# A change to a kernel

A Trainium2 kernel in raw Bass. Each change is traced through the code before it is run; then its result is given, and at the end why.

## The inputs

From the reference program:

~~~python
D_MODEL = 1024
BATCH = 1
SEQ = 512
DEPTH = 2
GRID_W = 64
CTX_LEN = 256
EPS = 1e-6
N_BRANCH = 4
BR_W = 512
CONV_K = 31
RET_HEADS = 4
RET_DIM = BR_W // RET_HEADS
MLSTM_HEADS = 4
MLSTM_DIM = BR_W // MLSTM_HEADS
MLSTM_CONV_K = 3
MLSTM_GATES = 4 * MLSTM_HEADS
ATTN_HEADS = 8
ATTN_KV_HEADS = 2
ATTN_DIM = BR_W // ATTN_HEADS
WINDOW = 128
BLOCK = 128
CHUNK = 128
ROPE_BASE = 10000.0
NEG_INIT = -1e30
PEER_HEADS = 8
PEER_KEYS = 128
PEER_EXPERTS = PEER_KEYS * PEER_KEYS
PEER_QDIM = 256
PEER_TOPK = 16
PEER_TOKENS = 128
CONV_IN = 2 * BR_W
RET_IN = 4 * BR_W
MLSTM_IN = 4 * BR_W + MLSTM_GATES
ATTN_IN = ATTN_HEADS * ATTN_DIM + 2 * ATTN_KV_HEADS * ATTN_DIM
GATE_IN = N_BRANCH * D_MODEL
IN_SPLITS = (CONV_IN, RET_IN, MLSTM_IN, ATTN_IN, GATE_IN)
P_IN = CONV_IN + RET_IN + MLSTM_IN + ATTN_IN + GATE_IN
kernel_name = "hybrid_gated_dit_peer_block"
~~~

The reference program's inputs, by name, type and shape:

~~~text
x: float32 [1, 512, 1024]
c: float32 [1, 1024]
ctx: float32 [1, 256, 1024]
c_ctx: float32 [1024]
mod_w: float32 [2, 1024, 6144]
mod_b: float32 [2, 6144]
norm1_g: float32 [2, 1024]
norm2_g: float32 [2, 1024]
w_in: float32 [2, 1024, 10000]
conv_w: float32 [2, 31, 512]
conv_b: float32 [2, 512]
conv_ln_g: float32 [2, 512]
conv_ln_b: float32 [2, 512]
ret_decay: float32 [2, 2, 4]
mlstm_conv_w: float32 [2, 3, 1024]
mlstm_conv_b: float32 [2, 1024]
mlstm_gate_b: float32 [2, 4, 4]
attn_sink: float32 [2, 8]
w_branch: float32 [2, 4, 512, 1024]
w_out: float32 [2, 1024, 1024]
peer_wq: float32 [2, 1024, 2048]
peer_keys: float32 [2, 2, 128, 128]
peer_u: float32 [2, 16384, 1024]
peer_v: float32 [2, 16384, 1024]
final_g: float32 [1024]
~~~

## The kernel

This version passes the check below. Parts that the changes do not touch are left out, as marked.

~~~python
from contextlib import ExitStack
import numpy as np
import concourse.bass as bass
from concourse import mybir
P = 128
D = 1024
KD = D // P
CTX, LAT = 256, 512
TOK = CTX + LAT
NB = TOK // P
CB = CTX // P
DEPTH = 2
GRID_W = 64
BR = 512
BB = BR // P
# ... lines 16 to 19 left out
NEG = -1e30
HEADS, TOPK, KEYS = 8, 16, 128
EXPERTS = KEYS * KEYS
SLOTS = HEADS * TOPK
NSCORE = 2 * HEADS * KEYS
P_IN = 10000
C_CONV_A, C_CONV_G = 0, 512
C_RQ, C_RK, C_RV, C_RG = 1024, 1536, 2048, 2560
C_MQ, C_MK, C_MV, C_MO, C_MG = 3072, 3584, 4096, 4608, 5120
C_AQ, C_AK = 5136, 5648
# ... lines 30 to 35 stand in the diff
URING, VRING, DRING = 8, 8, 8
F32 = mybir.dt.float32
U32 = mybir.dt.uint32
ALU = mybir.AluOpType
ACT = mybir.ActivationFunctionType
AX = mybir.AxisListType.X
SEG_CTX, SEG_LAT = (0, CTX), (CTX, LAT)
def out_segs(l):
    return [SEG_CTX, SEG_LAT] if l < DEPTH - 1 else [SEG_LAT]
def out_blocks(l):
    return list(range(NB)) if l < DEPTH - 1 else list(range(CB, NB))
ALL_SEGS = [SEG_CTX, SEG_LAT]
CONST = {}
def const_table():
    parts, at = [], 0
    def put(name, a):
# ... lines 52 to 54 left out
        parts.append(a)
# ... lines 56 to 85 left out
    return np.concatenate(parts, axis=1)
# ... lines 87 to 118 left out
class Flow:
# ... lines 120 to 127 left out
    def done(self, ins, sem, step=None, by=1):
        ins.then_inc(self.sem(sem), by)
# ... lines 130 to 133 left out
    def at(self, *step):
        sem, value = self.known[step] if self.known else ("first_building", 1)
        return self.sem(sem), value
    def mark(self, step, sem):
        self.sem(sem)
        self.marks[step] = (sem, self.count[sem])
def build(nc, ins, out, known):
    ctx = ExitStack()
    with ctx:
        fl = Flow(nc, ctx, known)
        at = fl.at
# ... lines 145 to 153 left out
        YS = take(4 * BB * TOK)
        HT = take(KD * TOK)
        WR = take(RING * KD * W)
# ... lines 157 to 168 left out
        WRr = WR.rearrange("p (r n) -> p r n", r=RING)
# ... lines 170 to 181 left out
        SIL = small(KD * 2)
# ... lines 183 to 191 left out
        def work(*sizes):
            at, got = 0, []
            for n in sizes:
                got.append(WK[:, at:at + n])
                at += n
            assert at <= WKN, (at, WKN)
            return got
# ... lines 199 to 214 left out
        def mlstm_work():
# ... lines 216 to 221 left out
            return dict(Q=blocks4(q), K=blocks4(k), V=blocks4(v_, NB), pad=blocks4(pad, 2),
                        C=[a.rearrange("p (x h e) -> p x h e", x=2, h=NH) for a in (c_, c2)],
                        N=[blocks4(a, 2) for a in (n_, n2)], cols=blocks4(cols, NB),
                        m0=m0, bc=blocks4(bc, 2), em=bc[:, 0:TOK], gw=blocks4(bc[:, TOK:TOK + KD * P], KD),
# ... lines 226 to 229 left out
        def attn_work():
            q, k, v_, raw, s_, p_, pt, y = work(BB * TOK, TOK, NB * P, 2 * LAT, 2 * 5 * P, 2 * 5 * P, 2 * 5 * P, 2 * BR)
            return dict(Q=blocks4(q), K=k, V=blocks4(v_, NB), raw=blocks4(raw, 2), S=blocks4(s_, 2), P=blocks4(p_, 2),
                        PT=blocks4(pt, 2), Y=blocks4(y, 2))
        def merge_work():
            gs, prd, _, acc, ga, tmp = work(4 * LAT, LAT, NB * D - 5 * LAT, KD * TOK, 2 * D, 2 * W)
            return blocks4(acc, KD), blocks4(gs, 4), prd, ga, tmp
        def out_work():
            y = [YS[:, x * D:(x + 1) * D] for x in range(6)]
            return WK[:, 0:NB * D].rearrange("p (b d) -> p b d", b=NB), YS[:, 0:2 * D], YS[:, 2 * D:4 * D], y[4], y[5]
        def peer_work():
            (h2, ga, hb, iu, iv, gb, dots, ac, w_, dg, inx, gnx, s_, sv, si, sif, cand, cand2, cv, ci, cu, cf, i1, i2,
             ce, cs) = work(NB * D, 2 * D, D, SLOTS, SLOTS, SLOTS, SLOTS, SLOTS, SLOTS, DRING * P, SLOTS, SLOTS,
                            NSCORE, 256, 256, 256, 256, 256, SLOTS, SLOTS, SLOTS, SLOTS, SLOTS, SLOTS, SLOTS, HEADS)
            ring = [YS[:, x * D:(x + 1) * D] for x in range(12)] + [HT[:, x * D:(x + 1) * D] for x in range(4)]
# ... lines 245 to 250 left out
                        ci=blocks4(ci.bitcast(U32), HEADS), cu=cu.bitcast(U32), cf=cf, i1=i1, i2=i2,
                        ce=blocks4(ce, HEADS), csum=cs)
        w_in = ins["w_in"]
        modr = ins["mod_rows"]
        rowsd = ins["mlstm_rows"]
        def w_view(a, k):
            return a.rearrange("(k p) n -> p k n", p=P)
        PLAN = []
        def plan(name, parts):
            PLAN.append((name, parts))
        def whole(src, k=KD):
            return [(lambda w: w[:, 0:k * W].rearrange("p (k n) -> p k n", k=k), src)]
        for l in range(DEPTH):
            for c in range(6 * D // W):
                plan(("mod", l, c), whole(w_view(ins["mod_w"][l], KD)[:, :, c * W:(c + 1) * W]))
        for l in range(DEPTH):
            v = w_view(w_in[l], KD)
            def cols(c0):
                return whole(v[:, :, c0:c0 + W])
            for h in range(2):
                plan(("conv_g", l, h), cols(C_CONV_G + h * W))
                plan(("conv_a", l, h), cols(C_CONV_A + h * W))
            for tag, c0 in (("rk", C_RK), ("rv", C_RV), ("rq", C_RQ), ("rg", C_RG),
                            ("mgate", None), ("mq", C_MQ), ("mk", C_MK), ("mv", C_MV), ("mo", C_MO)):
                if tag == "mgate":
                    plan((tag, l, 0), [(lambda w: w[:, 0:KD * 16].rearrange("p (k n) -> p k n", k=KD),
                                        v[:, :, C_MG:C_MG + 16])])
                    continue
                for h in range(2):
                    plan((tag, l, h), cols(c0 + h * W))
            plan(("akv", l, 0), cols(C_AK))
            for h in range(2):
                plan(("aq", l, h), [
                    ((lambda w, b=b, g=g: w[:, 0:KD * W].rearrange("p (k n) -> p k n", k=KD)
                      [:, :, b * P + g * AD:b * P + (g + 1) * AD]),
                     v[:, :, C_AQ + (g * 4 + 2 * h + b) * AD:C_AQ + (g * 4 + 2 * h + b + 1) * AD])
                    for b in range(2) for g in range(2)])
            for j in range(D // W):
                for i in range(4):
                    plan(("gate", l, j, i), cols(C_GATE + i * D + j * W))
                    plan(("branch", l, j, i), whole(w_view(ins["w_branch"][l, i], BB)[:, :, j * W:(j + 1) * W], BB))
            for j in range(D // W):
                plan(("out", l, j), whole(w_view(ins["w_out"][l], KD)[:, :, j * W:(j + 1) * W]))
            for part in range(2):
# ... lines 295 to 300 stand in the diff
                                             "peer")]
        stage_names.append("final")
        ENG = ("tensor", "vector", "scalar", "gpsimd")
        class Engine:
            def __init__(self, eng, name):
                self.eng, self.name, self.sem, self.first = eng, name, None, True
            def stage(self, s):
                if self.sem is not None:
                    self.finish()
                n = stage_names.index(s)
# ... lines 311 to 324 left out
            def step(self, *step):
                fl.count[self.sem] += 1
                if step:
                    fl.marks[step] = (self.sem, fl.count[self.sem])
                return fl.sem(self.sem), 1
# ... lines 330 to 334 left out
            def step(self):
                self.n += 1
                return fl.sem("route_steps"), 1
# ... lines 338 to 343 left out
        def bank_of(name):
            return banks[banks_of[name]]
        @block.tensor
        def _(eng):
            pe = Engine(eng, "tensor")
            mm = nc.tensor.matmul
            def bank(name):
                g = len(order)
                order.append(name)
                banks_of[name] = g % BANKS
                if g >= BANKS:
                    eng.wait_ge(*at("read", order[g - BANKS]))
                return banks[g % BANKS]
            def weight(name, k=KD):
                n = SLOT[name]
                eng.wait_ge(*at("loaded", name))
                return WRr[:, n % RING, 0:k * W].rearrange("p (k n) -> p k n", k=k)
            def used(name):
                fl.mark(("used", name), pe.sem)
            def project(tag, l, h, segs):
                w = weight((tag, l, h))
                for m in range(2):
                    for t0, n in segs:
                        b = bank((tag, l, 2 * h + m, t0))
                        for k in range(KD):
                            i = mm(b[:, 0:n], w[:, k, m * P:(m + 1) * P], HTk[:, k, t0:t0 + n],
                                   start=(k == 0), stop=(k == KD - 1))
                        i.then_inc(*pe.step("full", (tag, l, 2 * h + m, t0)))
                used((tag, l, h))
            def project_tok(tag, l, h, c0, n):
                w = weight((tag, l, h))
                for t in range(NB):
                    b = bank((tag + "_tok", l, h, t))
                    for k in range(KD):
                        i = mm(b[:, 0:n], HTk[:, k, t * P:(t + 1) * P], w[:, k, c0:c0 + n],
                               start=(k == 0), stop=(k == KD - 1))
                    i.then_inc(*pe.step("full", (tag + "_tok", l, h, t)))
            def rotate(tag, l, ms, perm, src):
                for m in ms:
                    b = bank((tag + "_rot", l, m))
                    eng.wait_ge(*at(tag + "_raw", l, m))
                    mm(b[:, :], const(perm), src(m), start=True, stop=True).then_inc(*pe.step("full", (tag + "_rot", l, m)))
            def norm_sums(tag, l, groups, y, sq, mean):
                for what, src in (("mean", y), ("var", sq)):
                    for t0, n in out_segs(l):
                        for g, blocks in enumerate(groups):
                            b = bank((tag, what, l, g, t0))
                            eng.wait_ge(*at(tag + "_" + what, l, g, t0))
                            for j, m in enumerate(blocks):
                                i = mm(b[:, 0:n], const(mean), src(m, t0, n), start=(j == 0), stop=(j == len(blocks) - 1))
                            i.then_inc(*pe.step("full", (tag, what, l, g, t0)))
            pe.stage("mod")
# ... lines 396 to 408 stand in the diff
                for t in range(NB):
                    for half in range(2):
                        b = bank(("xT", l, t, half))
                        eng.wait_ge(*at("xn", l, t))
                        for k in range(4):
                            i = nc.tensor.transpose(b[:, k * P:(k + 1) * P],
                                                    xn[t % 2][:, (half * 4 + k) * P:(half * 4 + k + 1) * P], ident)
                        i.then_inc(*pe.step("full", ("xT", l, t, half)))
                pe.stage(("ret", l))
                R = ret_work()
                CP, Y, SG, SQ, RS = conv_work()
# ... lines 420 to 425 left out
                for h in range(2):
                    project_tok("rv", l, h, 0, W)
                    used(("rv", l, h))
# ... lines 429 to 433 left out
                for c in range(NB):
                    b = bank(("rkT", l, c))
# ... lines 436 to 439 left out
                for d, chunks in ((0, scan_order(0)), (1, scan_order(1))):
                    for c in chunks[:-1]:
                        b = bank(("rS", l, d, c))
                        eng.wait_ge(*at("rkd", l, d, c))
                        for h in range(NH):
                            i = mm(b[:, h * P:(h + 1) * P], R["kd"][:, h, :], R["V"][:, c, h * P:(h + 1) * P],
# ... lines 446 to 469 left out
                M = mlstm_work()
# ... lines 471 to 538 left out
                A = attn_work()
# ... lines 540 to 620 left out
                def transposed(t):
                    for half in range(2):
# ... lines 623 to 627 left out
                        i.then_inc(*pe.step("full", ("hT", l, t, half)))
# ... lines 629 to 661 left out
                for b0, nb, base in peer_calls(l):
                    with eng.Fori(0, nb) as i:
                        for n in range(SLOTS):
# ... lines 665 to 668 left out
                            mm(banks[6][:, :], G["diag"][:, n % DRING, :], G["v"][n % VRING][:, 0:512],
                               start=(n == 0), stop=(n == SLOTS - 1))
                            mm(banks[7][:, :], G["diag"][:, n % DRING, :], G["v"][n % VRING][:, 512:1024],
# ... lines 672 to 675 left out
        def _(eng):
# ... lines 677 to 686 left out
                        fl.mark(("read", (tag, "mean", l, g, t0)), dv.sem)
# ... lines 688 to 697 left out
            def rope(tag, l, nb, cos, sin, raw, dst, between=lambda m: None):
                for m in range(nb):
                    eng.wait_ge(*at("full", (tag + "_rot", l, m)))
                    b = bank_of((tag + "_rot", l, m))
                    v.tensor_tensor(dst(m), raw(m), const(cos), ALU.mult).then_inc(*dv.step())
                    eng.wait_ge(*dv.latest())
                    v.tensor_tensor(raw(m), b[:, :], const(sin), ALU.mult).then_inc(*dv.step("read", (tag + "_rot", l, m)))
                    eng.wait_ge(*dv.latest())
                    v.tensor_tensor(dst(m), dst(m), raw(m), ALU.add).then_inc(*dv.step(tag + "_roped", l, m))
                    eng.wait_ge(*dv.latest())
# ... lines 708 to 723 stand in the diff
                xn = work(D, D)
                eng.wait_ge(*at("layer", l))
                for s in range(2):
                    v.scalar_tensor_tensor(SC1[:, s * KD:(s + 1) * KD], SC1[:, s * KD:(s + 1) * KD], 1.0,
                                                 par("n1g"), ALU.add, ALU.mult).then_inc(*dv.step())
                    eng.wait_ge(*dv.latest())
                fl.mark(("sc1", l), dv.sem)
                v.scalar_tensor_tensor(T8[0], LG, -1.0, LG, ALU.mult, ALU.max).then_inc(*dv.step("rabs", l))
                eng.wait_ge(*dv.latest())
# ... lines 733 to 737 left out
                for t in range(NB):
                    eng.wait_ge(*at("ssq", l, t))
                    v.tensor_scalar(RSQ[:, t:t + 1], SSQ[:, t:t + 1], 1.0 / D, EPS, ALU.mult, ALU.add).then_inc(*dv.step())
# ... lines 741 to 751 left out
                    for k in range(4):
                        kk = 4 + k
                        i = v.tensor_scalar(HTk[:, kk, t * P:(t + 1) * P], b[:, k * P:(k + 1) * P],
                                            SC1[:, s * KD + kk:s * KD + kk + 1], SH1[:, s * KD + kk:s * KD + kk + 1],
                                            ALU.mult, ALU.add)
                        i.then_inc(*dv.step())
                    fl.mark(("read", ("xT", l, t, 1)), dv.sem)
                dv.stage(("ret", l))
                R = ret_work()
                CP, Y, SG, SQ, RS = conv_work()
# ... lines 762 to 772 left out
                            v.tensor_tensor(CP[:, 2 * h + m, o:o + n], b[:, 0:n], SG[:, m, t0:t0 + n], ALU.mult).then_inc(*dv.step("read", ("conv_a", l, 2 * h + m, t0)))
                            eng.wait_ge(*dv.latest())
                    fl.mark(("conv_glu", l, h), dv.sem)
                def taps(h, t0, n):
                    cw, cb = par("conv_w"), par("conv_b")
                    o = pad_at(t0) - TAPS // 2
                    for j in range(TAPS):
                        for m in (2 * h, 2 * h + 1):
                            dst = Y[:, m, t0:t0 + n]
                            src = CP[:, m, o + j:o + j + n]
                            tap = cw[:, m * TAPS + j:m * TAPS + j + 1]
                            if j == 0:
                                v.tensor_scalar(dst, src, tap, cb[:, m:m + 1], ALU.mult, ALU.add).then_inc(*dv.step())
                            else:
                                eng.wait_ge(*dv.latest(1))
                                v.scalar_tensor_tensor(dst, src, tap, dst, ALU.mult, ALU.add).then_inc(*dv.step())
# ... lines 789 to 792 left out
                for h in range(NH):
# ... lines 794 to 798 left out
                    v.tensor_tensor(R["dec"][:, h, :], R["dec"][:, h, :], R["dtmp"][:, h, :], ALU.add).then_inc(*dv.step())
# ... lines 800 to 823 left out
                    v.tensor_copy(YSb[:, BB:2 * BB, c * P:(c + 1) * P], blocks4(b[:, :])).then_inc(*dv.step("read", ("ro", l, c)))
                    eng.wait_ge(*dv.latest())
                prev = None
                for d in range(2):
                    chunks = scan_order(d)
                    for n_, c in enumerate(chunks[:-1]):
                        if prev:
                            eng.wait_ge(*at("full", prev))
                        v.tensor_tensor(R["kd"], R["kt"][:, c, :].rearrange("p (h j) -> p h j", h=NH),
                                              KDEC[:, d * 4:d * 4 + 4].unsqueeze(2).to_broadcast([P, NH, P]), ALU.mult).then_inc(*dv.step("rkd", l, d, c))
# ... lines 834 to 839 left out
                            v.tensor_copy(new.rearrange("p h e -> p (h e)"), b[:, :]).then_inc(*dv.step("read", prev))
                            eng.wait_ge(*dv.latest())
                        else:
# ... lines 843 to 846 left out
                            v.tensor_tensor(new.rearrange("p h e -> p (h e)"), new.rearrange("p h e -> p (h e)"),
                                                 b[:, :], ALU.add).then_inc(*dv.step("read", prev))
# ... lines 849 to 876 left out
                M = mlstm_work()
                v.memset(M["gw"], 0.0).then_inc(*dv.step())
                eng.wait_ge(*dv.latest())
                eng.wait_ge(*at("loaded", ("mgate", l, 0)))
                src = WRr[:, SLOT[("mgate", l, 0)] % RING, 0:KD * 16].rearrange("p (k n) -> p k n", k=KD)
                for qd, kind in enumerate((0, 2, 1, 3)):
                    v.tensor_copy(M["gw"][:, :, 32 * qd:32 * qd + 4], src[:, :, 4 * kind:4 * kind + 4]).then_inc(*dv.step())
                fl.mark(("gw", l), dv.sem)
                fl.mark(("used", ("mgate", l, 0)), dv.sem)
                eng.wait_ge(*at("gate_bias", l))
                I, F_, B, A_, MM, MT, WP, EM, T = (M[x] for x in ("i", "f", "b", "a", "m", "mt", "wp", "em", "t"))
                for t0, n in ALL_SEGS:
                    eng.wait_ge(*at("full", ("mgate", l, t0)))
                    b = bank_of(("mgate", l, t0))
                    v.tensor_scalar(I[0:64, t0:t0 + n], b[0:64, 0:n], GB[0:64, 0:1], None, ALU.add).then_inc(*dv.step())
                    eng.wait_ge(*dv.latest())
                    v.tensor_scalar(F_[0:64, t0:t0 + n], b[64:128, 0:n], GB[64:128, 1:2], None, ALU.add).then_inc(*dv.step("read", ("mgate", l, t0)))
# ... lines 894 to 901 left out
                for d in range(2):
                    q = slice(32 * d, 32 * d + 32)
                    for c in range(NB):
                        s = chunk_slice(d, c)
                        v.tensor_tensor_scan(B[q, s], const("ones")[q, :], F_[q, s], 0.0, ALU.mult, ALU.add).then_inc(*dv.step())
# ... lines 907 to 912 left out
                for d in range(2):
                    q = slice(32 * d, 32 * d + 32)
                    for n_, c in enumerate(scan_order(d)):
# ... lines 916 to 920 left out
                        if n_ < NB - 1:
                            v.tensor_tensor(m0[q, n_ + 1:n_ + 2], MM[q, e:e + 1], B[q, e:e + 1], ALU.add).then_inc(*dv.step())
# ... lines 923 to 927 left out
                v.tensor_tensor(MT[0:64, :], B[0:64, :], MM[0:64, :], ALU.add).then_inc(*dv.step("mrowlogs", l))
# ... lines 929 to 932 left out
                for x, (tag, m) in enumerate(order_qk):
                    cw, cb = par("mconv_w"), par("mconv_b")
                    ch = m + (BB if tag == "mk" else 0)
                    for t0, n in (out_segs(l) if tag == "mq" else ALL_SEGS):
                        o = mpad_at(t0) - 1
                        pad = M["pad"][:, x % 2, :]
                        dst = M["Q" if tag == "mq" else "K"][:, m, t0:t0 + n]
                        eng.wait_ge(*at("mpad", l, tag, m, t0))
                        v.tensor_scalar(dst, pad[:, o:o + n], cw[:, 3 * ch:3 * ch + 1], cb[:, ch:ch + 1],
                                              ALU.mult, ALU.add).then_inc(*dv.step())
                        eng.wait_ge(*dv.latest())
                        for j in (1, 2):
                            v.scalar_tensor_tensor(dst, pad[:, o + j:o + j + n], cw[:, 3 * ch + j:3 * ch + j + 1],
                                                         dst, ALU.mult, ALU.add).then_inc(*dv.step())
# ... lines 947 to 964 left out
                for n_ in range(NB):
# ... lines 966 to 994 left out
                    for d, c in turn:
                        if n_ < NB - 1:
# ... lines 997 to 1001 left out
                                v.tensor_copy(flat(new), b[:, :]).then_inc(*dv.step("read", ("mC", l, d, c)))
                                eng.wait_ge(*at("full", ("mn", l, d, c)))
                                b = bank_of(("mn", l, d, c))
                                v.tensor_copy(nn, b[:, 0:4]).then_inc(*dv.step("read", ("mn", l, d, c)))
                            else:
# ... lines 1007 to 1009 left out
                                v.tensor_tensor(new, old, dec.to_broadcast([P, NH, P]), ALU.mult).then_inc(*dv.step())
# ... lines 1011 to 1014 left out
                                v.tensor_tensor(flat(new), flat(new), b[:, :], ALU.add).then_inc(*dv.step("read", ("mC", l, d, c)))
                                eng.wait_ge(*at("full", ("mn", l, d, c)))
                                b = bank_of(("mn", l, d, c))
                                v.tensor_tensor(nn, nn, b[:, 0:4], ALU.add).then_inc(*dv.step("read", ("mn", l, d, c)))
                    for d, c in turn:
                        bc, den = M["bc"][:, d, :], M["den"][d]
                        if c in out_blocks(l):
# ... lines 1022 to 1025 left out
                            v.tensor_tensor(den, b[:, :], den, ALU.max).then_inc(*dv.step("read", ("mden", l, d, c)))
# ... lines 1027 to 1033 left out
                                v.tensor_tensor(y, h4(b[:, :]), h4(den), ALU.mult).then_inc(*dv.step("read", ("mnum", l, d, c)))
                            else:
                                v.tensor_tensor(den, b[:, :], den, ALU.mult).then_inc(*dv.step("read", ("mnum", l, d, c)))
                                eng.wait_ge(*dv.latest())
                                v.tensor_tensor(y, y, h4(den), ALU.add).then_inc(*dv.step())
# ... lines 1039 to 1052 left out
                A = attn_work()
# ... lines 1054 to 1078 left out
                        fl.mark(("read", ("aloc", l, t, h)), dv.sem)
# ... lines 1080 to 1094 left out
                def divided(t, h):
                    eng.wait_ge(*at("aexp", l, t, h))
                    v.tensor_tensor(DN[:, h:h + 1], SUM[:, h:h + 1], SE[:, h:h + 1], ALU.add).then_inc(*dv.step())
# ... lines 1098 to 1117 left out
                for j in range(D // W):
                    for i_ in range(4):
                        for m in range(2):
                            for t0, n in out_segs(l):
# ... lines 1122 to 1127 left out
                                    v.tensor_tensor(acc, b[:, 0:n], g, ALU.mult).then_inc(*dv.step("read", ("branch", l, j, i_, m, t0)))
                                    eng.wait_ge(*dv.latest())
                                else:
                                    v.tensor_tensor(PRD[:, 0:n], b[:, 0:n], g, ALU.mult).then_inc(*dv.step("read", ("branch", l, j, i_, m, t0)))
                                    eng.wait_ge(*dv.latest())
                                    v.tensor_tensor(acc, acc, PRD[:, 0:n], ALU.add).then_inc(*dv.step())
# ... lines 1134 to 1140 left out
                    v.tensor_copy(HTk[:, 4:8, t * P:(t + 1) * P], b[:, :].rearrange("p (k i) -> p k i", k=4)).then_inc(*dv.step("read", ("hT", l, t, 1)))
                eng.wait_ge(*at("ga1", l))
                for t in out_blocks(l):
                    s = 0 if t >= CB else 1
                    for j in range(D // W):
# ... lines 1146 to 1148 left out
                        v.tensor_tensor(tmp, b[:, 0:W], GA[:, s * D + j * W:s * D + (j + 1) * W], ALU.mult).then_inc(*dv.step("read", ("out", l, j, t)))
                        eng.wait_ge(*dv.latest())
                        x = Xb[:, t, j * W:(j + 1) * W]
                        v.tensor_tensor(x, x, tmp, ALU.add).then_inc(*dv.step("added", l, j, t))
                    if t == out_blocks(l)[0]:
                        eng.wait_ge(*at("mod2", l))
                        for s_ in range(2):
                            sc = SC2[:, s_ * D:(s_ + 1) * D]
                            v.scalar_tensor_tensor(sc, sc, 1.0, G2, ALU.add, ALU.mult).then_inc(*dv.step())
                    eng.wait_ge(*at("ssq2", l, t))
                    v.tensor_scalar(RSQ[:, t:t + 1], SSQ[:, t:t + 1], 1.0 / D, EPS, ALU.mult, ALU.add).then_inc(*dv.step())
# ... lines 1160 to 1166 left out
                    v.tensor_tensor(H2[:, t, :], H2[:, t, :], SH2[:, s * D:(s + 1) * D], ALU.add).then_inc(*dv.step("h2", l, t))
# ... lines 1168 to 1176 left out
                    v.tensor_copy(YSb[:, 2 * h + 1, t0:t0 + n], b[:, 0:n]).then_inc(*dv.step("read", ("wq0", l, 2 * h + 1, t0)))
# ... lines 1178 to 1196 left out
                def candidates(r, h):
# ... lines 1198 to 1200 left out
                    v.tensor_tensor(CAND.rearrange("p (a b) -> p a b", a=TOPK), a, b_, ALU.add).then_inc(*r.step())
# ... lines 1202 to 1221 left out
                def pick_keys(r, x):
# ... lines 1223 to 1236 left out
                    v.tensor_reduce(G["i1" if x == 0 else "i2"], OH, AX, ALU.add).then_inc(*r.step())
                    eng.wait_ge(*r.latest())
                def experts(r):
                    v.scalar_tensor_tensor(G["i2"], G["i1"], float(KEYS), G["i2"], ALU.mult, ALU.add).then_inc(*r.step())
                    eng.wait_ge(*r.latest())
                    v.tensor_scalar(G["idx"], G["i2"], float(l * EXPERTS), None, ALU.add).then_inc(*r.step())
                    eng.wait_ge(*r.latest())
                def gates(r, nth):
                    eng.wait_ge(fl.sem("scores_exp"), nth + 1)
                    v.tensor_reduce(G["csum"], G["ce"], AX, ALU.add).then_inc(*r.step())
# ... lines 1247 to 1249 left out
                    v.tensor_tensor(G["gate"].rearrange("p (h k) -> p h k", h=HEADS), G["ce"],
                                    G["csum"].unsqueeze(2).to_broadcast([P, HEADS, TOPK]), ALU.mult).then_inc(*r.step())
# ... lines 1252 to 1269 left out
                for b0, nb, base in peer_calls(l):
                    s = 0 if b0 >= CB else 1
                    with eng.Fori(0, nb) as i:
# ... lines 1273 to 1319 left out
                        v.tensor_tensor(X[:, bass.ds(i * D + b0 * D, 512)], X[:, bass.ds(i * D + b0 * D, 512)],
                                        banks[6][:, :], ALU.add).then_inc(fl.sem("half_added"), 1)
                        eng.wait_ge(fl.sem("indices_staged"), routed(l, it + 1) + 1)
                        eng.wait_ge(fl.sem("half_added"), it + 1)
                        v.tensor_tensor(X[:, bass.ds(i * D + (b0 * D + 512), 512)], X[:, bass.ds(i * D + (b0 * D + 512), 512)],
                                        banks[7][:, :], ALU.add).then_inc(fl.sem("residual_added"), 1)
# ... lines 1326 to 1329 left out
            for t in range(CB, NB):
                eng.wait_ge(*at("ssq2", DEPTH, t))
                v.tensor_scalar(RSQ[:, t:t + 1], SSQ[:, t:t + 1], 1.0 / D, EPS, ALU.mult, ALU.add).then_inc(*dv.step())
                eng.wait_ge(*dv.latest())
                v.reciprocal(RSQ[:, t:t + 1], RSQ[:, t:t + 1]).then_inc(*dv.step("rsq2", DEPTH, t))
                eng.wait_ge(*dv.latest())
                eng.wait_ge(*at("rs2", DEPTH, t))
# ... lines 1337 to 1340 left out
        def _(eng):
            sc = Engine(eng, "scalar")
            act = nc.scalar.activation
            def norm_side(tag, l, groups, y, sq, rs):
# ... lines 1345 to 1350 left out
                for t0, n in out_segs(l):
                    for g, blocks in enumerate(groups):
                        eng.wait_ge(*at("full", (tag, "var", l, g, t0)))
                        b = bank_of((tag, "var", l, g, t0))
                        act(rs(g, t0, n), b[:, 0:n], ACT.Sqrt, bias=EPSC).then_inc(*sc.step(tag + "_root", l, g, t0))
                        fl.mark(("read", (tag, "var", l, g, t0)), sc.sem)
# ... lines 1357 to 1360 left out
            act(SIL, SIL, ACT.Silu).then_inc(*sc.step("silu_c"))
            eng.wait_ge(*sc.latest())
            for l in range(DEPTH):
# ... lines 1364 to 1368 left out
                act(T8[2], T8[1], ACT.Ln, bias=1.0).then_inc(*sc.step("rln", l))
# ... lines 1370 to 1378 left out
                for t in range(NB):
# ... lines 1380 to 1386 left out
                    for k in range(4):
                        act(HTk[:, k, t * P:(t + 1) * P], b[:, k * P:(k + 1) * P], ACT.Identity,
                                  bias=SH1[:, s * KD + k:s * KD + k + 1], scale=SC1[:, s * KD + k:s * KD + k + 1]).then_inc(*sc.step())
                    fl.mark(("read", ("xT", l, t, 0)), sc.sem)
                sc.stage(("ret", l))
                R = ret_work()
                CP, Y, SG, SQ, RS = conv_work()
# ... lines 1394 to 1403 left out
                            fl.mark(("read", ("conv_g", l, 2 * h + m, t0)), sc.sem)
# ... lines 1405 to 1410 left out
                for tag, scale, dst in (("rk", float(P) ** -0.5, "K"), ("rq", 1.0, "Q")):
                    for m in range(BB):
                        for t0, n in (ALL_SEGS if tag == "rk" else out_segs(l)):
                            eng.wait_ge(*at("full", (tag, l, m, t0)))
                            b = bank_of((tag, l, m, t0))
                            if t0 == 0:
                                act(R[dst][:, m, 0:n], b[:, 0:n], ACT.Copy, scale=scale).then_inc(*sc.step("read", (tag, l, m, t0)))
# ... lines 1418 to 1423 left out
                                fl.mark(("read", (tag, l, m, t0)), sc.sem)
# ... lines 1425 to 1440 left out
                        fl.mark(("read", ("rg", l, m, t0)), sc.sem)
                sc.stage(("mlstm", l))
                M = mlstm_work()
# ... lines 1444 to 1447 left out
                act(T[0:64, :], T[0:64, :], ACT.Ln, bias=1.0).then_inc(*sc.step("mln", l))
# ... lines 1449 to 1465 left out
                        fl.mark(("read", (tag, l, m, t0)), sc.sem)
                for tag, m in order_qk:
                    for t0, n in (out_segs(l) if tag == "mq" else ALL_SEGS):
                        eng.wait_ge(*at("mconv", l, tag, m, t0))
                        dst = M["Q" if tag == "mq" else "K"][:, m, t0:t0 + n]
                        act(dst, dst, ACT.Silu).then_inc(*sc.step())
# ... lines 1472 to 1486 left out
                        fl.mark(("read", ("mo", l, m, t0)), sc.sem)
                sc.stage(("attn", l))
                A = attn_work()
                for tag, nbk in (("ak", 1), ("aq", BB)):
                    for m in range(nbk):
                        for t0, n in (ALL_SEGS if tag == "ak" else out_segs(l)):
                            eng.wait_ge(*at("full", (tag, l, m, t0)))
                            b = bank_of((tag, l, m, t0))
                            if t0 == 0:
                                dst = A["K"][:, 0:n] if tag == "ak" else A["Q"][:, m, 0:n]
                                act(dst, b[:, 0:n], ACT.Copy).then_inc(*sc.step("read", (tag, l, m, t0)))
# ... lines 1498 to 1503 left out
                                fl.mark(("read", (tag, l, m, t0)), sc.sem)
                seq_th = [(t, h) for t in out_blocks(l) for h in range(AH)]
                MX, NM, SE, DN, RC, SUM = AW
                for x in range(len(seq_th) + 2):
                    if x < len(seq_th):
# ... lines 1509 to 1515 left out
                        act(SE[:, h:h + 1], SINK[:, h:h + 1], ACT.Exp, bias=NM[:, h:h + 1]).then_inc(*sc.step("aexp", l, t, h))
# ... lines 1517 to 1525 left out
                            fl.mark(("read", ("apl", l, t, h)), sc.sem)
# ... lines 1527 to 1545 left out
                                fl.mark(("read", ("gate", l, j, i_, m, t0)), sc.sem)
# ... lines 1547 to 1569 left out
                        fl.mark(("read", ("score", l, t, g)), sc.sem)
# ... lines 1571 to 1613 left out
            SQX = YS[:, 0:D]
            for t in range(CB, NB):
                act(SQX, Xb[:, t, :], ACT.Square, accum_out=SSQ[:, t:t + 1]).then_inc(*sc.step("ssq2", DEPTH, t))
                eng.wait_ge(*sc.latest())
            for t in range(CB, NB):
                eng.wait_ge(*at("rsq2", DEPTH, t))
                act(RSB[:, t:t + 1], RSQ[:, t:t + 1], ACT.Sqrt).then_inc(*sc.step("rs2", DEPTH, t))
                eng.wait_ge(*sc.latest())
            sc.finish()
        @block.gpsimd
        def _(eng):
            po = Engine(eng, "gpsimd")
            po.stage("mod")
            for name in ("dots_done", "v_summed", "residual_added"):
# ... lines 1628 to 1642 stand in the diff
                po.stage(("norm", l))
                po.stage(("ret", l))
                if l:
                    dma(ins["parked"].rearrange("b p d -> p b d"), Xb[:, CB:NB, :], "x_parked", ("x_parked", l))
                po.stage(("mlstm", l))
                M = mlstm_work()
                if l == 0:
                    eng.wait_ge(*at("gb_zero"))
                for x, (kind, p0) in enumerate(((0, 0), (2, 32))):
                    dma(GB[p0:p0 + 4, 0:1], ins["mlstm_gate_b"][l, kind].rearrange("(h o) -> h o", o=1), "gate_bias_loaded")
                    dma(GB[64 + p0:64 + p0 + 4, 1:2], ins["mlstm_gate_b"][l, kind + 1].rearrange("(h o) -> h o", o=1),
# ... lines 1654 to 1656 left out
                for d in range(2):
                    for kind, rows in enumerate((M["m"], M["wp"], M["em"])):
                        dma(rowsd[d, :, kind].rearrange("c (h i) -> h c i", h=NH),
                            rows[32 * d:32 * d + 4, :].rearrange("h (c i) -> h c i", c=NB), "rows_stored")
                fl.mark(("rows_stored", l), "rows_stored")
                eng.wait_ge(*at("rows_stored", l))
                for n_ in range(NB):
                    for d in range(2):
# ... lines 1665 to 1669 left out
                        dma(M["bc"][:, d, :], rowsd[d:d + 1, c].rearrange("o k n -> o (k n)").partition_broadcast(P)
# ... lines 1671 to 1678 left out
                utab = ins["peer_u"]
                vtab = ins["peer_v"]
# ... lines 1681 to 1711 left out
        def _(eng):
            def dma(dst, src, sem, step=None, slow=False):
                fl.done(eng.dma_start(dst, src, allow_slow_non_contiguous=slow), sem, step, by=16)
            dma(CT, ins["consts"], "params_loaded")
            dma(Xb[:, 0:CB, :], ins["ctx"][0].rearrange("(b p) d -> p b d", p=P), "params_loaded")
            dma(Xb[:, CB:NB, :], ins["x"][0].rearrange("(b p) d -> p b d", p=P), "params_loaded")
            dma(SIL, ins["cvec"], "params_loaded")
            fl.mark(("params",), "params_loaded")
            def layer_vectors(l):
# ... lines 1721 to 1723 left out
                eng.wait_ge(*at("mod_stored", l))
                if l == 0:
                    eng.wait_ge(*at("mod_stored", 0))
                dma(PR, ins["params"][l], "layer_loaded")
                dma(LG, ins["ret_decay"][l].rearrange("(o d) h -> o (d h)", o=1).to_broadcast([P, 8]), "layer_loaded")
                dma(SINK, ins["attn_sink"][l:l + 1, :].to_broadcast([P, AH]), "layer_loaded")
                dma(KEYT, ins["keysT"][l], "layer_loaded")
                for s in range(2):
                    for dst, part in ((SH1, 0), (SC1, 1)):
                        dma(dst[:, s * KD:(s + 1) * KD], modr[l, s, part * D:(part + 1) * D].rearrange("(k p) -> p k", p=P),
# ... lines 1734 to 1744 stand in the diff
                if name == ("branch", l, 0, 3):
                    for e in ENG:
                        eng.wait_ge(*at("end", e, ("attn", l)))
                    GA = merge_work()[3]
                    for s in range(2):
                        dma(GA[:, s * D:(s + 1) * D], modr[l, s:s + 1, 2 * D:3 * D].to_broadcast([P, D]), "ga1_loaded")
                    if l == 0:
                        dma(Xb[:, 0:CB, :], ins["ctx"][0].rearrange("(b p) d -> p b d", p=P), "ga1_loaded")
                        dma(Xb[:, CB:NB, :], ins["x"][0].rearrange("(b p) d -> p b d", p=P), "ga1_loaded")
                    else:
                        dma(Xb[:, CB:NB, :], ins["parked"].rearrange("b p d -> p b d"), "ga1_loaded")
                    fl.mark(("ga1", l), "ga1_loaded")
                if name == ("out", l, D // W - 1):
# ... lines 1758 to 1760 left out
                    for s in range(2):
                        dma(SC2[:, s * D:(s + 1) * D], modr[l, s:s + 1, 4 * D:5 * D].to_broadcast([P, D]), "mod2_loaded")
                        dma(SH2[:, s * D:(s + 1) * D], modr[l, s:s + 1, 3 * D:4 * D].to_broadcast([P, D]), "mod2_loaded")
                    dma(G2, ins["norm2_g"][l:l + 1, :].to_broadcast([P, D]), "mod2_loaded")
                    fl.mark(("mod2", l), "mod2_loaded")
                if name == ("wq1", l, HEADS * 256 // W - 1):
# ... lines 1767 to 1769 left out
                    for s in range(2):
                        dma(G["ga"][:, s * D:(s + 1) * D], modr[l, s:s + 1, 5 * D:6 * D].to_broadcast([P, D]), "ga2_loaded")
                    fl.mark(("ga2", l), "ga2_loaded")
                    if l + 1 < DEPTH:
# ... lines 1774 to 1776 left out
            for e in ENG:
                eng.wait_ge(*at("end", e, ("peer", DEPTH - 1)))
            dma(work(D)[0], ins["final_g"].rearrange("(o d) -> o d", o=1).to_broadcast([P, D]), "final_g_loaded", ("final_g",))
            for t in range(CB, NB):
                eng.wait_ge(*at("result", t))
                dma(out[0, (t - CB) * P:(t - CB + 1) * P, :], Xb[:, t, :], "result_stored")
# ... lines 1783 to 1787 left out
def program(nc, ins, out, known):
    scratch = {"parked": nc.dram_tensor("parked", (NB - CB, P, D), F32).ap(),
               "mod_rows": nc.dram_tensor("mod_rows", (DEPTH, 2, 6 * D), F32).ap(),
               "mlstm_rows": nc.dram_tensor("mlstm_rows", (2, NB, 3, BR), F32).ap()}
# ... lines 1792 to 1809 left out
def kernel(**inputs):
# ... lines 1811 to 1814 left out
    for _ in range(2):
        nc = bacc.Bacc("TRN2", target_bir_lowering=False, num_devices=1)
        ins = {k: nc.dram_tensor(f"in_{k}", a.shape, F32, kind="ExternalInput").ap() for k, a in arrays.items()}
# ... lines 1818 to 1821 left out
~~~

## The check

Each version is built for the chip and then run in the instruction-level simulator with its race detector on. The run must end, and the outputs must be finite and agree with the reference within bounds. A version can fail by a data race, a semaphore race, a deadlock, NaN or inf, wrong values, a read of memory that it has not written, or a refusal by the build. The simulator fills memory that was never written with NaN and refuses most reads of bytes that still belong to an earlier tile.

## Change 1, to the kernel above

~~~diff
--- before.py
+++ after.py
@@ -30,6 +30,9 @@
 C_GATE = 5904
 W = 256
 RING = 4
+COLS = 4
+MOD_RING = 8
+MOD_GROUPS = 6 * D // W // COLS
 CPAD = TOK + 4 * (TAPS // 2)
 MPAD = TOK + 4
 BANKS = 8
@@ -295,6 +298,12 @@
                 for j in range(HEADS * 256 // W):
                     plan((f"wq{part}", l, j), whole(w_view(ins["peer_wq"][l], KD)[:, :, j * W:(j + 1) * W]))
         SLOT = {name: n for n, (name, _) in enumerate(PLAN)}
+        MODS = DEPTH * MOD_GROUPS * COLS
+        def mod_slot(n):
+            n %= MOD_RING
+            return WRr[:, n, :] if n < RING else YS[:, (n - RING) * KD * W:(n - RING + 1) * KD * W]
+        def mod_rows(a, j, l):
+            return a[32 * j:32 * j + 2, l * MOD_GROUPS * W:(l + 1) * MOD_GROUPS * W].rearrange("p (g n) -> p g n", g=MOD_GROUPS)
         stage_names = ["mod"]
         for l in range(DEPTH):
             stage_names += [(s, l) for s in ("norm", "ret", "mlstm", "attn", "merge", "out", "peerq", "route",
@@ -396,13 +405,20 @@
             eng.wait_ge(*at("params"))
             eng.wait_ge(*at("silu_c"))
             for l in range(DEPTH):
-                for c in range(6 * D // W):
-                    w = weight(("mod", l, c))
-                    b = bank(("mod", l, c))
+                for g in range(MOD_GROUPS):
+                    b = bank(("mod", l, g))
+                    w = []
+                    for j in range(COLS):
+                        name = ("mod", l, g * COLS + j)
+                        eng.wait_ge(*at("loaded", name))
+                        w.append(mod_slot(SLOT[name]).rearrange("p (k n) -> p k n", k=KD))
                     for k in range(KD):
-                        i = mm(b[0:2, 0:W], SIL[:, 2 * k:2 * k + 2], w[:, k, :], start=(k == 0), stop=(k == KD - 1))
-                    i.then_inc(*pe.step("full", ("mod", l, c)))
-                    used(("mod", l, c))
+                        for j in range(COLS):
+                            i = mm(b[32 * j:32 * j + 2, 0:W], SIL[:, 2 * k:2 * k + 2], w[j][:, k, :],
+                                   start=(k == 0), stop=(k == KD - 1), tile_position=(0, 32 * j))
+                    i.then_inc(*pe.step("full", ("mod", l, g)))
+                    for j in range(COLS):
+                        used(("mod", l, g * COLS + j))
             for l in range(DEPTH):
                 pe.stage(("norm", l))
                 xn = work(D, D)
@@ -708,16 +724,16 @@
                     between(m)
                 fl.mark((tag + "_ready", l), dv.sem)
             dv.stage("mod")
-            MR, MB = work(6 * D, 6 * D)
+            MR, MB = work(DEPTH * MOD_GROUPS * W, DEPTH * MOD_GROUPS * W)
             eng.wait_ge(*at("params"))
+            eng.wait_ge(*at("mod_b"))
             for l in range(DEPTH):
-                eng.wait_ge(*at("mod_b", l))
-                if l:
-                    eng.wait_ge(*at("mod_stored", l - 1))
-                for c in range(6 * D // W):
-                    eng.wait_ge(*at("full", ("mod", l, c)))
-                    b = bank_of(("mod", l, c))
-                    v.tensor_tensor(MR[0:2, c * W:(c + 1) * W], b[0:2, 0:W], MB[0:2, c * W:(c + 1) * W], ALU.add).then_inc(*dv.step("read", ("mod", l, c)))
+                for g in range(MOD_GROUPS):
+                    eng.wait_ge(*at("full", ("mod", l, g)))
+                    b = bank_of(("mod", l, g))
+                    for j in range(COLS):
+                        v.tensor_tensor(mod_rows(MR, j, l)[:, g, :], b[32 * j:32 * j + 2, 0:W], mod_rows(MB, j, l)[:, g, :],
+                                        ALU.add).then_inc(*dv.step("read", ("mod", l, g)))
                 fl.mark(("mod_rows", l), dv.sem)
             for l in range(DEPTH):
                 dv.stage(("norm", l))
@@ -1628,15 +1644,18 @@
                 eng.sem_inc(fl.sem(name), 1)
             fl.done(nc.gpsimd.memset(AW_EPS, EPS), "eps_set", ("eps",))
             fl.done(nc.gpsimd.memset(GB, 0.0), "gb_zero", ("gb_zero",))
-            MR, MB = work(6 * D, 6 * D)
+            MR, MB = work(DEPTH * MOD_GROUPS * W, DEPTH * MOD_GROUPS * W)
             def dma(dst, src, sem, step=None):
                 fl.done(eng.dma_start(dst, src), sem, step, by=16)
             for l in range(DEPTH):
-                if l:
-                    eng.wait_ge(*at("mod_rows", l - 1))
-                dma(MB[0:2, :], ins["mod_b"][l:l + 1, :].to_broadcast([2, 6 * D]), "mod_bias_loaded", ("mod_b", l))
+                bias = ins["mod_b"][l:l + 1, :].to_broadcast([2, 6 * D]).rearrange("s (g j n) -> j s g n", g=MOD_GROUPS, j=COLS)
+                for j in range(COLS):
+                    dma(mod_rows(MB, j, l), bias[j], "mod_bias_loaded", ("mod_b",))
+            for l in range(DEPTH):
                 eng.wait_ge(*at("mod_rows", l))
-                dma(modr[l], MR[0:2, :], "mod_rows_stored", ("mod_stored", l))
+                rows = modr[l].rearrange("s (g j n) -> j s g n", g=MOD_GROUPS, j=COLS)
+                for j in range(COLS):
+                    dma(rows[j], mod_rows(MR, j, l), "mod_rows_stored", ("mod_stored", l))
             eng.wait_ge(*at("mod_stored", DEPTH - 1))
             eng.sem_inc(*po.step())
             for l in range(DEPTH):
@@ -1734,11 +1753,17 @@
                             "layer_loaded", slow=True)
                 fl.mark(("layer", l), "layer_loaded")
             for n, (name, parts) in enumerate(PLAN):
-                if n >= RING:
+                if n < MODS:
+                    if n >= MOD_RING:
+                        eng.wait_ge(*at("used", PLAN[n - MOD_RING][0]))
+                    for dst, src in parts:
+                        dma(dst(mod_slot(n)), src, f"weights_loaded{n % MOD_RING}")
+                    fl.mark(("loaded", name), f"weights_loaded{n % MOD_RING}")
+                else:
                     eng.wait_ge(*at("used", PLAN[n - RING][0]))
-                for dst, src in parts:
-                    dma(dst(WRr[:, n % RING, :]), src, f"weights_loaded{n % RING}")
-                fl.mark(("loaded", name), f"weights_loaded{n % RING}")
+                    for dst, src in parts:
+                        dma(dst(WRr[:, n % RING, :]), src, f"weights_loaded{n % RING}")
+                    fl.mark(("loaded", name), f"weights_loaded{n % RING}")
                 l = name[1]
                 if name[0] == "mod" and l == DEPTH - 1 and name[2] == 6 * D // W - 1:
                     layer_vectors(0)
~~~

### Trace

1. The diff in order.
   - Constants: COLS=4, MOD_RING=8, MOD_GROUPS = 6*1024/256/4 = 6.
   - Helpers: MODS=48; `mod_slot` maps four slots to WR and four to YS; `mod_rows` picks two partitions at 32j.
   - Tensor: 24 single-chunk banks per layer become 6 banks, each holding four column tiles.
   - Vector: MR/MB become 3072 columns each; one `mod_b` wait; the per-layer `mod_stored` wait is gone; four adds per group.
   - Gpsimd: eight bias DMAs up front on `mod_bias_loaded`; four stores per layer on `mod_rows_stored`.
   - Sync: an eight-slot ring with semaphores `weights_loaded0..7` for n<48, then the old ring of four.

2. Slots and space. KD*W = 2048 floats. `mod_slot(7)` is YS[:, 6144:8192], and YS holds 4*4*768 = 12288, so it fits. MR and MB take 6144 columns of WK where the old pair took 12288. Layer 1 rows run over columns 1536:3072 at partitions 32j and 32j+1, with j=3 giving 96 and 97. Two layers no longer share MR bytes. All are in bounds.

3. Ring reuse. For n=8, sync waits for `used` of plan 0, which is marked after group 0's last matmul. For n=47 the wait is on 39, in group 9. Could the change of ring at n=48 overwrite a live slot? n=48 writes WR slot 0, last held by n=40. The wait is `used` of 44, in group 11, and PE's count there is later than group 10's, which read 40. n=51 waits for 47 and replaces 43. The TensorE page says matmuls complete in program order, so this closes.

4. Weight semaphores. `weights_loaded0` receives n=0,8,...,40, then 48,52. Each load follows PE's use of the preceding occupant, and that use followed PE's wait for its load. Load 48 on semaphore 0 follows `used` 44, hence the wait for 40. Increments and waits alternate. Slots 4..7 serve only mod loads.

5. Tensor operands. `b[32*j:32*j+2, 0:W]` with `tile_position=(0, 32 * j)`: K=128 starts at row 0, M=2, outputs start at 0, 32, 64, 96. The Trainium skill's tensor page asks that the column tile equal the output's start partition, and it does. Do four interleaved groups in one bank clear one another? The skill's PSUM page makes the zero region bank × written quadrants, so `start` at k=0 for j=1 leaves quadrant 0 alone. Each j has one start and one stop. Different column tiles may share the bank. N=256 is 1024 bytes, inside a bank.

6. PE completion. Only the last `i` (k=7, j=3) increments; in-order matmul completion covers j=0..2. The four `used` marks all take that count. Vector waits for `full` before any read, so no read meets PE in the bank.

7. Vector reads. The four adds all mark `("read", ("mod", l, g))`, leaving the value of the fourth. Group 8 takes bank 0 again and waits for that value; Vector is strict FIFO, so the earlier three adds are included. Each add has one PSUM input and one SBUF input at the same partitions 32j. MR regions are disjoint, so the adds need no wait among themselves. Bank order shifts by 36 entries, yet each later reuse waits through `order[g - BANKS]`. The waits in front of the direct use of banks 6 and 7 are left out.

8. Bias. Eight DMAs of 16 each give 128, and the key `("mod_b",)` is overwritten until it holds 128. Vector waits for 128, the total, so every bias row has landed. MB rows 0,1,32,33,64,65,96,97 are exactly those read. The source view `s (g j n) -> j s g n` gives [2,6,256] for each j, and chunk 4g+j matches the plan name. The store view inverts it the same way.

9. Stores. The fourth store of layer 0 marks `("mod_stored", 0)` at 64; layer 1's marks 128. Gpsimd's lines are `eng.wait_ge(*at("mod_rows", l))` followed by four DMAs. After layer 0's stores are issued, the only gate for layer 1's stores is `mod_rows` 1, a Vector count. Formerly Vector ran `eng.wait_ge(*at("mod_stored", l - 1))` before its layer 1 adds, so `mod_rows` 1 implied that layer 0's store had finished. That wait is removed. It is not needed for MR bytes, since the column ranges are disjoint; is it needed for the semaphore?

10. Who waits for 64? Sync's `layer_vectors(0)`, called after n=47 has been issued, does `eng.wait_ge(*at("mod_stored", l))` with l=0, value 64, and then reads modr[0] into SH1 and SC1. Issuing n=47 needs only group 9, before Vector finishes groups 10 and 11. Layer 1's stores can then be in flight around this wait. Could 64 be reached without all of layer 0? Eight DMAs can post up to 128 on one semaphore: 60 from layer 0 and 4 from layer 1 make 64. The skill's DMA page says engines finish independently, each posting its own +1, and warns of this arithmetic for DMAs in flight sharing a semaphore. Sharing gpsimd's queue does not order completions.

11. Could another line order them? Gpsimd waits for `mod_stored` 1 only after issuing all eight stores. The printed second wait in `layer_vectors` repeats `("mod_stored", 0)`, the same 64. Three lines at its head are left out and cannot be relied on. From the printed lines, the wait for 64 can be met by different sets of increments. Layer 1's wait at 128 is the total and is sound.

12. YS after mod. Its later readers and writers are behind stage waits that are partly left out; nothing printed in norm touches YS before Vector and PE leave mod. This remains a smaller doubt.

13. Weighing. Tiling, ring, bank reuse and bias loads close. The threshold of 64 on `mod_rows_stored` is unordered against layer 1's increments in structure, whatever the timing. A stale read of modr[0] would be its consequence, and the ambiguous wait comes before that read. The forecast is a semaphore race; a builder objection to the tiled fp32 matmul is a lesser possibility.

Verdict before the run: it fails with a semaphore race (chance of passing: 14 in 100).

### Result

The version failed with a semaphore race.

~~~text
SemaphoreRace: Pool (I-22982) increments semaphore 232:mod_rows_stored from 64 to 80 and is not ordered after SP (I-27760)'s wait for it >= 64, which can be met by Pool (I-22977) (incremented it to 16), Pool (I-22978) (incremented it to 32), Pool (I-22979) (incremented it to 48), Pool (I-22980) (incremented it to 64) and also by Pool (I-22978) (incremented it to 32), Pool (I-22979) (incremented it to 48), Pool (I-22980) (incremented it to 64) and this update: on hardware the wait may pass after either.
~~~

## Trying a fix

Steps 9 and 10 found it. Pool (I-22977) to (I-22980) are layer 0's four stores, reaching 64; Pool (I-22982) belongs to layer 1 and takes 64 to 80. Gpsimd must wait for `("mod_stored", 0)` between the layers; Vector's removed wait can stay out.

~~~diff
--- before.py
+++ after.py
@@ -1654,4 +1654,6 @@
             for l in range(DEPTH):
                 eng.wait_ge(*at("mod_rows", l))
+                if l:
+                    eng.wait_ge(*at("mod_stored", l - 1))
                 rows = modr[l].rearrange("s (g j n) -> j s g n", g=MOD_GROUPS, j=COLS)
                 for j in range(COLS):
~~~

Layer 1's increments now come after all four that SP's wait for 64 counts, so none of them can help meet it. No count changes, and layer 0's stores need nothing later, so no deadlock arises. `mod_bias_loaded` is waited for only at its total of 128. A hidden fault in the tiled matmuls or in the reuse of YS remains possible but looks the lesser chance. Chance of passing: 86 in 100.

The patched version passed the check.

The run confirms that one wait on gpsimd, between the two layers' stores, is enough and that Vector's removed wait can stay out; the patched version was not run on a chip. The patch cures the fault. It gives up any overlap of layer 1's stores with layer 0's. A semaphore for each layer, named in the `dma(rows[j], ...)` line, would be another place to mend.

## Why change 1 failed

A wait for at least a count is safe from an increment outside that count if the increment is ordered after the wait, or after the increments that the wait counted. Layer 1's stores had neither order. The Trainium skill's DMA page gives the ground: DMAs in flight on one semaphore can satisfy a wait before the earlier one has landed.

Before the change, Vector's wait before its layer 1 adds held layer 1's store behind layer 0's. On a chip Sync could read stale `modr[0]` into SH1 and SC1. The layer 1 work in between probably makes that rare; this is inferred, and no version was run on a chip.

The trace in hindsight. The forecast was right, and steps 9 and 10 decided it. Step 10's mix of 60 and 4 single increments is the chip's form of the mix of whole DMAs in the message. The patched version leaves the tiled matmuls and the ring of eight as they were and passes, so the builder objection of step 13 is unfounded and the check met no fault in the reuse of YS that step 12 doubted. Step 12 rested on left-out stage waits, step 7 left the direct use of banks 6 and 7 open, and step 11 set aside three unseen lines.

To carry over. When a change drops a wait because the buffers no longer overlap, check whether that wait also kept later DMAs from incrementing a semaphore on which an engine waits for an intermediate total.
